# A change to a kernel

A Trainium2 kernel in raw Bass. Each change is traced through the code before it is run; then its result is given, and at the end why.

## The inputs

From the reference program:

~~~python
D_MODEL = 2048
BATCH = 1
SEQ = 512
DEPTH = 1
MLA_V_DIM = 128
MLA_HEADS = (D_MODEL // 2) // MLA_V_DIM
MLA_NOPE_DIM = 128
MLA_ROPE_DIM = 64
MLA_QK_DIM = MLA_NOPE_DIM + MLA_ROPE_DIM
Q_LORA_RANK = 512
KV_LORA_RANK = 512
ROPE_THETA = 10000.0
SWA_HEAD_DIM = 64
SWA_HEADS = (D_MODEL // 2) // SWA_HEAD_DIM
SWA_KV_HEADS = 2
SWA_GROUP = SWA_HEADS // SWA_KV_HEADS
WINDOW = 128
NUM_BUCKETS = 32
MAX_DISTANCE = 128
Q_BLOCK = 128
MIX_WIDTH = MLA_HEADS * MLA_V_DIM + SWA_HEADS * SWA_HEAD_DIM
D_FF = ((-(-8 * D_MODEL // 3)) + 255) // 256 * 256
IN_SIZES = (Q_LORA_RANK, KV_LORA_RANK, MLA_ROPE_DIM,
            SWA_HEADS * SWA_HEAD_DIM, SWA_KV_HEADS * SWA_HEAD_DIM, SWA_KV_HEADS * SWA_HEAD_DIM)
IN_WIDTH = sum(IN_SIZES)
RMS_EPS = 1e-6
NEG_INF = -1e30
kernel_name = "hymba_mla_swa_sink_t5_sandwich"
_drawn_inputs = setup_inputs
def setup_inputs(seed: int = 0) -> dict:
    key = jax.random.key(seed)
    ks = jax.random.split(key, 20)
    f32 = jnp.float32
    def w(k, shape, fan_in):
        return jax.random.normal(k, shape, f32) * fan_in ** -0.5
    def gain(k, shape):
        return 1.0 + 0.05 * jax.random.normal(k, shape, f32)
    x = jax.random.normal(ks[0], (BATCH, SEQ, D_MODEL), f32)
    positions = jnp.broadcast_to(jnp.arange(SEQ, dtype=jnp.int32)[None, :], (BATCH, SEQ))
    return {
        "x": x,
        "positions": positions,
        "g_mix_pre": gain(ks[1], (DEPTH, D_MODEL)),
        "w_in": w(ks[2], (DEPTH, D_MODEL, IN_WIDTH), D_MODEL),
        "g_cq": gain(ks[3], (DEPTH, Q_LORA_RANK)),
        "g_ckv": gain(ks[4], (DEPTH, KV_LORA_RANK)),
        "w_uq": w(ks[5], (DEPTH, Q_LORA_RANK, MLA_HEADS * MLA_QK_DIM), Q_LORA_RANK),
        "w_ukv": w(ks[6], (DEPTH, KV_LORA_RANK, MLA_HEADS * (MLA_NOPE_DIM + MLA_V_DIM)), KV_LORA_RANK),
        "sinks": 0.5 * jax.random.normal(ks[7], (DEPTH, SWA_HEADS), f32),
        "rel_bias": 0.5 * jax.random.normal(ks[8], (NUM_BUCKETS, SWA_HEADS), f32),
        "w_o": w(ks[9], (DEPTH, MIX_WIDTH, D_MODEL), MIX_WIDTH),
        "g_mix_post": gain(ks[10], (DEPTH, D_MODEL)),
        "g_ffn_pre": gain(ks[11], (DEPTH, D_MODEL)),
        "w_gate": w(ks[12], (DEPTH, D_MODEL, D_FF), D_MODEL),
        "w_up": w(ks[13], (DEPTH, D_MODEL, D_FF), D_MODEL),
        "w_down": w(ks[14], (DEPTH, D_FF, D_MODEL), D_FF),
        "g_ffn_post": gain(ks[15], (DEPTH, D_MODEL)),
    }
def setup_inputs(seed=0):
    import zlib
    import numpy as np
    out = dict(_drawn_inputs(seed))
    spreads = {}
    factors = {'sinks': 8.0}
    for name, (base, spread) in spreads.items():
        noise = np.random.default_rng([zlib.crc32(name.encode()), seed]).standard_normal(out[name].shape)
        drawn = base * np.exp(spread * noise) if base else spread * noise
        out[name] = __import__('jax').numpy.asarray(drawn.astype(out[name].dtype))
    for name, factor in factors.items():
        out[name] = (out[name] * factor).astype(out[name].dtype)
    return out
~~~

## The kernel

This version passes the check below. Parts that the changes do not touch are left out, as marked.

~~~python
import math
from contextlib import ExitStack
import numpy as np
import concourse.bass as bass
from concourse import mybir
F32 = mybir.dt.float32
F32R = mybir.dt.float32r
I32 = mybir.dt.int32
ALU = mybir.AluOpType
ACT = mybir.ActivationFunctionType
AX = mybir.AxisListType
P = 128
# ... lines 13 to 84 left out
def build(nc, x, positions, g_mix_pre, w_in, g_cq, g_ckv, w_uq, w_ukv, sinks, rel_bias, w_o,
          g_mix_post, g_ffn_pre, w_gate, w_up, w_down, g_ffn_post, buckets, inv_freq, out):
    ctx = ExitStack()
    with ctx:
# ... lines 89 to 464 left out
        S3_0, S2_0, S3_1, S4_0, S2_1, S4_1 = range(1, 7)
        SUMS_DONE = {(2, 0): S2_0, (2, 1): S2_1, (3, 0): S3_0, (3, 1): S3_1,
                     (4, 0): S4_0, (4, 1): S4_1}
# ... lines 468 to 868 left out
        def _(act):
# ... lines 870 to 1088 left out
            def x_squares(t):
                act.wait_ge(x1_ready, t + 1)
                act.wait_ge(o_sq, 8 if t < 2 else 16)
                for h in range(2):
                    act.wait_ge(sumsq_x, TB + 2 * t + h)
                    nc.scalar.activation(junk5[:, :], x1[t // 2][:, t % 2, 1024 * h:1024 * h + 1024], ACT.Square,
                                         accum_out=ss4[:, t, h:h + 1]).then_inc(sumsq_x, 1)
# ... lines 1096 to 1120 left out
            for i in range(O_PANELS):
                half, g, j, cb, kg = o_panel(i)
                if 2 <= i < O_PANELS - 2:
                    split_hi(Q_OUT + i + 2, (Q_OUT + i) % 2)
                    if j >= 6:
                        for t in range(2):
                            mix_square(half, cb, t)
                if i == 16:
                    root_of(0, 2, 4)
                if i in (18, 20):
                    x_squares(i // 2 - 9)
                if i in (20, 22):
                    x_copies(0, i // 2 - 10)
                if i in (22, 23):
                    x_form_hi((0, 5)[i - 22])
                if i in (26, 27):
                    split_early_hi(i - 26)
            def split_unit_hi(b, f_, v):
                u = unit_no(b, f_, v)
                if u >= 5:
                    act.wait_ge(u_done, u - 2)
                elif u == 2:
                    act.wait_ge(used, Q_FFN)
                else:
                    act.wait_ge(lo_ready, Q_FFN)
                if f_ == 1:
                    act.wait_ge(g_sum, t1_count(b, v // 2))
                elif f_ in (2, 3, 6):
                    if b == 0 and f_ != 2:
                        act.wait_ge({3: t3_in, 6: t4_in}[f_][v // 2], 16)
                    else:
                        act.wait_ge(g_sum, sums_before(b) + {2: 2, 3: 4, 6: 6}[f_] + v // 2 + 1)
                else:
                    act.wait_ge(*loaded(b, {0: "b11", 4: "b22", 5: "b21" if b else "b21 first"}[f_], v // 2))
                nc.scalar.activation(unit_place(u)[0][:, :, :], unit_source(b, f_, v), ACT.Copy).then_inc(u_hi, 1)
            def copy_p1(b):
                act.wait_ge(u_done, 28 * b + 4)
                if b:
                    act.wait_ge(h_tr, 4 * b - 1)
                else:
                    act.wait_ge(x1_out, 16 * TB)
                nc.scalar.activation(c_p1[:, :, :], product_bank(b, 0)[:, :, :], ACT.Copy).then_inc(p1_copied, 1)
            def silu(b, i):
                c, rows, _ = h_block(i)
                act.wait_ge(c_added, max(c_count(b, k) for k in (3, 4, 5, 6)[:i + 1]))
                act.wait_ge(x_rstd, 1)
                nc.scalar.activation(c[:, 0, 0:256], c[:, 0, 0:256], ACT.Silu, scale=rstd[:, 2 * rows:2 * rows + 1])
                nc.scalar.activation(c[:, 1, 0:256], c[:, 1, 0:256], ACT.Silu,
                                     scale=rstd[:, 2 * rows + 1:2 * rows + 2]).then_inc(c_silu, 1)
            def take_ht(b, i):
                act.wait_ge(h_tr, 4 * b + i + 1)
                if b:
                    act.wait_ge(h_lo, h_form(b - 1, 3 if i == 0 else 6) + 1)
                else:
                    act.wait_ge(x1_out, 16 * TB)
                nc.scalar.activation(ht[:, h_block(i)[2], :, :],
                                     pair_[(7 * b + 3 + i) % 4][:, 0, :].rearrange("p (j n) -> p j n", j=2),
                                     ACT.Copy).then_inc(ht_taken, 1)
            def form_of_h_hi(b, i):
                m = h_form(b, i)
                act.wait_ge(ht_taken, 4 * b + 4)
                if i in (0, 1, 2, 6):
                    act.wait_ge(h_sum, 4 * b + {0: 1, 1: 2, 2: 3, 6: 4}[i])
                place, stored = h_place(b, i)
                if (b < ROUNDS - 1 or i <= 0) and m >= 2:
                    act.wait_ge(stored, 16 * (m // 2))
                nc.scalar.activation(place[:, :, 0, :], h_source(i), ACT.Copy).then_inc(h_hi, 1)
            H_HI_AT = {(3, 1): 0, (3, 3): 1, (4, 2): 2, (5, 0): 3, (5, 3): 4, (6, 1): 5, (6, 2): 6}
            def first_units(pos, v0=0, v1=4):
                for v in range(v0, v1):
                    split_unit_hi(0, order(0)[pos], v)
            for t in range(2):
                mix_square(1, 2, t)
            for t in range(2):
                mix_square(1, 3, t)
            first_units(0, 0, 1)
            root_of(2, 3, 5)
            first_units(0, 1, 2)
            root_of(3, 4, 6)
            first_units(1, 0, 2)
            x_copies(1, 0)
            first_units(1, 2, 3)
            first_units(1, 3, 4)
# ... lines 1204 to 1214 stand in the diff
            x_squares(3)
            first_units(3, 1, 2)
            x_form_hi(3, 0)
            first_units(3, 2, 3)
            copy_p1(0)
            first_units(3, 3, 4)
            x_form_hi(3, 1)
            first_units(4, 0, 1)
            x_form_hi(4, 0)
            first_units(4, 1, 2)
            x_form_hi(4, 1)
            first_units(4, 2, 3)
            root_of(0, TB, 7)
            first_units(4, 3, 4)
            x_form_hi(6, 0)
            first_units(5, 0, 1)
            x_form_hi(6, 1)
            first_units(5, 1, 4)
            first_units(6, 0, 1)
            silu(0, 0)
            first_units(6, 1, 4)
            take_ht(0, 0)
            for b in range(1, ROUNDS):
                for f_ in range(7):
                    for v in range(4):
                        split_unit_hi(b, f_, v)
                        if (f_, v) == (1, 2):
                            copy_p1(b)
                        if (f_, v) == (5, 0):
                            silu(b, 0)
                        if (f_, v) == (6, 0):
                            take_ht(b, 0)
                        if (f_, v) == (6, 1):
                            silu(b, 1)
                        if (f_, v) == (0, 0):
                            if b == 1:
                                silu(0, 1)
                            silu(b - 1, 2)
                        if (f_, v) == (0, 1):
                            take_ht(b - 1, 1)
                        if (f_, v) == (1, 0):
                            take_ht(b - 1, 2)
                        if (f_, v) == (1, 1):
                            silu(b - 1, 3)
                        if (f_, v) == (2, 1):
                            take_ht(b - 1, 3)
                        if b > EXTRA and (f_, v) == (2, 2):
                            form_of_h_hi(b - 1, -1)
                        if (f_, v) in H_HI_AT:
                            form_of_h_hi(b - 1, H_HI_AT[f_, v])
            def form_hi(n):
                it, f_, c, cb, np_ = product(n)
                if n < 2:
                    act.wait_ge(u_done, 28 * ROUNDS - 8)
                elif n < 4:
                    act.wait_ge(u_lo, 28 * ROUNDS - 4)
                    act.wait_ge(g_sum, sums_before(ROUNDS))
                elif n == 14:
                    act.wait_ge(d_done, 12)
                else:
                    act.wait_ge(d_done, n - 3)
                if n == 15:
                    act.wait_ge(h_last_out[0], 16 * 4)
                if n == 16:
                    act.wait_ge(h_last_out[1], 16 * 2)
                    act.wait_ge(h_lo, forms_before(ROUNDS))
                if f_ in SUM_OF:
                    act.wait_ge(d_sum, 4 * it + SUM_OF[f_] + 1)
                elif f_ == 0:
                    act.wait_ge(b11_in, 16 * (it + 1))
                elif f_ == 4:
                    act.wait_ge(b22_in, 16 * (it + 1))
                else:
                    act.wait_ge(b21_in, 16 * (it + 1))
                nc.scalar.activation(ring(ring_hi, n), weights_form(f_, np_), ACT.Copy).then_inc(d_hi, 1)
            def product_copy(n):
                _, f_, _, cb, _ = product(n)
                act.wait_ge(d_done, n + 1)
                nc.scalar.activation(y_of(f_, cb), pair_[product_pair(n)][:, :, :], ACT.Copy).then_inc(d_copied, 1)
            def plain_hi(n):
# ... lines 1295 to 1350 left out
        def _(dve):
# ... lines 1352 to 1666 left out
            def x_sum_of(which):
                j = {S3_0: 0, S2_0: 0, S4_0: 0}.get(which, 1)
                a11, a12, a21, a22 = a11_raw(j), x_raw(4, j), x_raw(1, j), x_raw(6, j)
                s2, s3 = x_raw(2, j), x_raw(3, j)
                if which in (S3_0, S3_1):
                    dve.wait_ge(x_scaled, 16 + 8 * j + 8)
                    last = nc.vector.tensor_tensor(s3, a11, a21, ALU.subtract)
                elif which in (S2_0, S2_1):
                    dve.wait_ge(x_sum, (S3_0, S3_1)[j])
                    last = nc.vector.tensor_tensor(s2, a22, s3, ALU.subtract)
                else:
                    dve.wait_ge(x_sum, (S2_0, S2_1)[j])
                    last = nc.vector.tensor_tensor(a12, a12, s2, ALU.subtract)
                last.then_inc(x_sum, 1)
            def x_form_lo(f_, j=0):
                dve.wait_ge(x_hi, x_count(f_, j))
                if f_ in (0, 5):
                    raw_form = (x_a11 if f_ == 0 else x_a12)[:, :, :]
                    dst, hi = xf_lo[f_][:, :, :], f(xf_hi[f_][:, :, :])
                else:
                    a = slice(4 * j, 4 * j + 4)
                    raw_form, dst, hi = x_raw(f_, j), xf_lo[f_][:, a, :], f(xf_hi[f_][:, a, :])
                    if f_ != 1:
                        dve.wait_ge(x_sum, (S4_0, S4_1)[j])
                nc.vector.tensor_tensor(dst, raw_form, hi, ALU.subtract).then_inc(x_lo, 1)
# ... lines 1692 to 1697 left out
            def weight_sum(b, form, half):
                s1, s2, s3 = (w_slot[slot][half][:, :, :] for slot in slots(b))
                t1 = w_early[:, :, :] if (b, half) == (0, 1) else s2
                if form == 1:
                    dve.wait_ge(*loaded(b, "b11", half))
                    dve.wait_ge(*loaded(b, "b12", half))
                    nc.vector.tensor_tensor(t1, t1, s1, ALU.subtract).then_inc(g_sum, 1)
                elif form == 2:
                    dve.wait_ge(*loaded(b, "b22", half))
                    dve.wait_ge(u_lo, unit_no(b, 1, 2 * half + 1) + 1)
                    dve.wait_ge(g_sum, t1_count(b, half))
                    if (b, half) == (0, 0):
                        dve.wait_ge(used, Q_FFN)
                    a, c = (s3, t1) if b else (t1, s3)
                    nc.vector.tensor_tensor(s2, a, c, ALU.subtract).then_inc(g_sum, 1)
                elif form == 3:
                    dve.wait_ge(g_sum, sums_before(b) + half + 3)
                    dve.wait_ge(u_lo, unit_no(b, 0, 2 * half + 1) + 1)
                    nc.vector.tensor_tensor(s1, s2, s1, ALU.subtract).then_inc(g_sum, 1)
                else:
                    dve.wait_ge(*loaded(b, "b21", half))
                    dve.wait_ge(g_sum, sums_before(b) + half + 5)
                    dve.wait_ge(u_lo, unit_no(b, 2, 2 * half + 1) + 1)
                    nc.vector.tensor_tensor(s2, s1, s2, ALU.subtract).then_inc(g_sum, 1)
            mix_lo(1)
            for i in range(2, O_PANELS - 2):
                half, g, j, cb, kg = o_panel(i)
                split_lo(Q_OUT + i + 2, (Q_OUT + i) % 2)
                if i == 6:
                    dve.wait_ge(gpost_in, 16)
                if j >= 6:
                    for t in range(2):
                        mix_take(half, cb, t)
                if i == 16:
                    group_rstd(0, 2, 8, 4, 1, lambda: None)
                if i in (17, 18):
                    residual(i - 17)
                if i in (23, 24):
                    x_form_lo((0, 5)[i - 23])
                if i in (26, 27):
                    split_unit_lo(0, 0, i - 24)
                if i == 29:
                    weight_sum(0, 1, 1)
            def c_sum(b, k):
                p1, u, v, w = (t[:, :, :] for t in (c_p1, c_u, c_v, c_w))
                dst, a, f_ = ((u, p1, 2), (v, u, 1), (w, u, 3), (u, v, 3), (v, v, 4), (p1, p1, 5), (w, w, 6))[k]
                dve.wait_ge(u_done, unit_no(b, max(f_, 2) if b or f_ != 5 else 2, 3) + 1)
                if k == 0:
                    dve.wait_ge(p1_copied, b + 1)
                else:
                    dve.wait_ge(c_added, c_count(b, k) - 1)
                if b and k < 3:
                    dve.wait_ge(h_tr, 4 * b - 4 + (1, 2, 4)[k])
                turned = b == 0 and f_ in (2, 3)
                nc.vector.tensor_tensor(dst, a, product_bank(b, f_)[:, :, :],
                                        ALU.subtract if turned else ALU.add).then_inc(c_added, 1)
            def gate(b, i):
                c, rows, _ = h_block(i)
                dve.wait_ge(c_silu, 4 * b + i + 1)
                for t in range(2):
                    last = nc.vector.scalar_tensor_tensor(
                        out=c[:, t, 0:256], in0=c[:, t, 256:512], scalar=rstd[:, 2 * rows + t:2 * rows + t + 1],
                        in1=c[:, t, 0:256], op0=ALU.mult, op1=ALU.mult)
                last.then_inc(c_gated, 1)
            def form_of_h_sum(b, k):
                a11, a12, a21, a22 = (ht[:, m, :, :] for m in range(4))
                s3, s2 = h_s34[:, :, :], h_s2[:, :, :]
                if k == 0:
                    dve.wait_ge(ht_taken, 4 * b + 4)
                    dve.wait_ge(h_lo, forms_before(b))
                if k:
                    dve.wait_ge(h_sum, 4 * b + k)
                if k == 1 and b >= EXTRA:
                    dve.wait_ge(h_lo, h_form(b, -1) + 1)
                if k == 3:
                    dve.wait_ge(h_lo, h_form(b, 0) + 1)
                dst, a, c, op = ((s3, a11, a21, ALU.subtract), (a21, a21, a22, ALU.add), (s2, a22, s3, ALU.subtract),
                                 (s3, a12, s2, ALU.subtract))[k]
                nc.vector.tensor_tensor(dst, a, c, op).then_inc(h_sum, 1)
            def form_of_h_lo(b, i):
                m = h_form(b, i)
                dve.wait_ge(h_hi, m + 1)
                place, _ = h_place(b, i)
                nc.vector.tensor_tensor(place[:, :, 1, :], h_source(i), f(place[:, :, 0, :]),
                                        ALU.subtract).then_inc(h_lo, 1)
            H_LO_AT = {(3, 2): 0, (4, 0): 1, (4, 3): 2, (5, 1): 3, (6, 0): 4, (6, 2): 5, (6, 3): 6}
            def first_units(pos, v0=0, v1=4):
                for v in range(v0, v1):
                    split_unit_lo(0, order(0)[pos], v)
            mix_take(1, 2, 0)
            mix_take(1, 2, 1)
            def last_takes():
                mix_take(1, 3, 0)
                mix_take(1, 3, 1)
            group_rstd(2, 3, 15, 5, 2, last_takes)
            residual(2)
            group_rstd(3, 4, 16, 6, 3, lambda: first_units(0, 0, 1))
            residual(3)
            first_units(0, 1, 2)
            first_units(1, 0, 2)
            x_sum_of(S3_0)
            first_units(1, 2, 3)
            weight_sum(0, 1, 0)
            first_units(1, 3, 4)
# ... lines 1802 to 1813 stand in the diff
            x_sum_of(S4_1)
            weight_sum(0, 2, 1)
            first_units(3, 0, 1)
            x_form_lo(2, 1)
            first_units(3, 1, 2)
            first_units(3, 2, 3)
            x_form_lo(3, 0)
            first_units(3, 3, 4)
            first_units(4, 0, 1)
            x_form_lo(3, 1)
            first_units(4, 1, 2)
            x_form_lo(4, 0)
            dve.wait_ge(sumsq_x, 3 * TB)
            link(nc.vector.tensor_reduce(ssum, ss4[:, :, 0:2], AX.X, ALU.add))
            nc.vector.tensor_scalar(mean, ssum, 1.0 / D, EPS, ALU.mult, ALU.add).then_inc(mean_done, 1)
            first_units(4, 2, 3)
            c_sum(0, 0)
            c_sum(0, 1)
            first_units(4, 3, 4)
            c_sum(0, 5)
            x_form_lo(4, 1)
            first_units(5, 0, 1)
            x_form_lo(6, 0)
            dve.wait_ge(root_done, 7)
            inverse_root(mean, root, y0, yy, cc_, rstd).then_inc(x_rstd, 1)
            dve.wait_ge(x_rstd, 1)
            first_units(5, 1, 2)
            x_form_lo(6, 1)
            first_units(5, 2, 3)
            c_sum(0, 2)
            c_sum(0, 3)
            first_units(5, 3, 4)
            first_units(6, 0, 2)
            gate(0, 0)
            first_units(6, 2, 3)
            c_sum(0, 4)
            first_units(6, 3, 4)
            for b in range(1, ROUNDS):
                for f_ in range(7):
                    for v in range(4):
                        at = (f_, v)
                        split_unit_lo(b, f_, v)
                        if at in ((0, 0), (0, 2)):
                            weight_sum(b, 1, v // 2)
                        if at == (0, 1):
                            if b == 1:
                                gate(0, 1)
                            gate(b - 1, 2)
                        if at == (1, 0):
                            c_sum(b - 1, 6)
                        if at in ((1, 1), (1, 3)):
                            weight_sum(b, 2, v // 2)
                        if at == (1, 2):
                            gate(b - 1, 3)
                        if at in ((2, 0), (2, 2)):
                            weight_sum(b, 3, v // 2)
                        if b > EXTRA and at == (2, 3):
                            form_of_h_lo(b - 1, -1)
                        if at == (3, 0):
                            form_of_h_sum(b - 1, 0)
                            form_of_h_sum(b - 1, 1)
                        if at == (3, 1):
                            form_of_h_sum(b - 1, 2)
                        if at == (3, 2):
                            c_sum(b, 0)
                            c_sum(b, 1)
                        if at == (4, 2):
                            c_sum(b, 2)
                            c_sum(b, 3)
                        if at in ((5, 1), (5, 3)):
                            weight_sum(b, 6, v // 2)
                        if at == (5, 1):
                            gate(b, 0)
                        if at == (6, 0):
                            c_sum(b, 4)
                        if at == (6, 2):
                            gate(b, 1)
                        if at == (6, 3):
                            c_sum(b, 5)
                        if at in H_LO_AT:
# ... lines 1894 to 2485 left out
~~~

## The check

Each version is built for the chip and then run in the instruction-level simulator with its race detector on. The run must end, and the outputs must be finite and agree with the reference within bounds. A version can fail by a data race, a semaphore race, a deadlock, NaN or inf, wrong values, a read of memory that it has not written, or a refusal by the build. The simulator fills memory that was never written with NaN and refuses most reads of bytes that still belong to an earlier tile. The race detector takes semaphore waits and drains, with what follows from them, as order. Queue order serves between TensorE's matmuls and transposes, except in the row-tile case below; on another engine it does not order a compute instruction's write after an earlier compute instruction's read, whatever the distance. It also counts as data races, when nothing orders them, two engines on one PSUM bank and 32-partition quadrant, reads included; two matmuls from different row tiles of one tiling mode into one bank and quadrant; and two Pool instructions in which different Q7 cores both read or both write the same 16 partitions, the cores being counted from each operand's start partition. A wait on an engine's compute instruction covers its earlier compute instructions. Most reads of SBUF or PSUM bytes last written under another tensor's name are refused, padding included.

## Change 1, to the kernel above

~~~diff
--- before.py
+++ after.py
@@ -1204,11 +1204,10 @@
             x_copies(1, 1)
             first_units(2, 0, 1)
             x_form_hi(1, 0)
-            first_units(2, 1, 2)
+            first_units(2, 1, 3)
+            x_squares(2)
             x_form_hi(1, 1)
             x_form_hi(2, 0)
-            first_units(2, 2, 3)
-            x_squares(2)
             first_units(2, 3, 4)
             x_form_hi(2, 1)
             first_units(3, 0, 1)
@@ -1802,12 +1801,12 @@
             x_sum_of(S2_0)
             x_sum_of(S3_1)
             first_units(2, 0, 1)
+            weight_sum(0, 2, 0)
             x_form_lo(1, 0)
             first_units(2, 1, 2)
-            x_form_lo(1, 1)
-            weight_sum(0, 2, 0)
             x_sum_of(S4_0)
             first_units(2, 2, 3)
+            x_form_lo(1, 1)
             x_sum_of(S2_1)
             x_form_lo(2, 0)
             first_units(2, 3, 4)
~~~

### Trace

1. The diff, hunk by hunk.
- ACT hunk: `first_units(2, 1, 2)` and `first_units(2, 2, 3)` become `first_units(2, 1, 3)`. `x_squares(2)` now stands before `x_form_hi(1, 1)` and `x_form_hi(2, 0)`. Touched: u_hi, x_hi, sumsq_x, junk5, ss4.
- DVE hunk, first move: `weight_sum(0, 2, 0)` goes from after `first_units(2, 1, 2)` and `x_form_lo(1, 1)` to directly after `first_units(2, 0, 1)`. Touched: g_sum, u_lo, and slots s2 and s3 of half 0.
- DVE hunk, second move: `x_form_lo(1, 1)` goes after `x_sum_of(S4_0)` and `first_units(2, 2, 3)`. Touched: x_lo, x_sum, xf_lo[1].

2. ACT increment order. The x_form_hi calls still run (1,0), (1,1), (2,0), (2,1), so the x_hi counts keep their meaning. Units of position 2 still go v = 0, 1, 2, 3, so u_hi keeps its meaning. `x_squares(2)` waits x1_ready 3, o_sq 16, then sumsq_x TB+4 and TB+5. Its squares still come before `x_squares(3)`. x1_ready 3 appears to come from `residual(2)`, issued on DVE well before this hunk. No new ACT wait points at something later on DVE through this move.

3. ACT `first_units(2, 2, 3)` one place earlier: unit u = 10 waits `u_done >= u - 2` = 8, plus its source. Does unit 8 or less need x_form(1,1)? u_done 8 covers units 0 to 7, positions 0 and 1, whose x forms are issued earlier. That closes.

4. DVE x_sum order. Before: S2_0, S3_1, S4_0, S2_1, S4_1. After: the same. `S3_0, S2_0, S3_1, S4_0, S2_1, S4_1 ...` with `range(1, 7)` gives S4_0 = 4 and S2_1 = 5, which still hold. S4_0 writes `x_raw(4, 0)` and `x_form_lo(1, 1)` reads `x_raw(1, 1)`, a source that S2_1 only reads later through other tensors. x_lo order is (1,0), (1,1), (2,0), unchanged.

5. `weight_sum(0, 2, 0)`, form 2, half 0. Its waits are `loaded(0, "b22", 0)`, `dve.wait_ge(u_lo, unit_no(b, 1, 2 * half + 1) + 1)`, i.e. unit_no(0, 1, 1) + 1, then g_sum t1_count(0, 0), then `used` Q_FFN. It writes s2, and t1 is s2 for half 0, so the u_lo wait protects T1 until units v = 0 and 1 of form 1 are split. Question: has DVE issued those two splits at the new place?

6. The position of form 1 in `order(0)` is in omitted lines, so it has to come from printed ones. Can it be position 0? The early calls `split_unit_lo(0, 0, i - 24)` at i = 26, 27 do v = 2, 3 of form 0, and `first_units(0, 0, 1)`, `first_units(0, 1, 2)` supply the missing v = 0, 1. Position 0 is form 0. Can it be position 1? Form 1, v = 0 makes ACT wait `g_sum, t1_count(0, 0)`, supplied by `weight_sum(0, 1, 0)`. DVE issues that only after `first_units(1, 2, 3)`, so position 1 as form 1 would read half 0 of T1 before it exists. Hence form 1 stands at position 2 or later. The x order 0, 5, 1, 2, 3, 4, 6 matches position 2.

7. Counts. With form 1 at position 2, unit_no(0, 1, 1) = 4·2 + 1 = 9, and the wait is u_lo >= 10. Units split by DVE at the new place: two early, two in position 0, four in position 1, and `first_units(2, 0, 1)` one: nine. The body of split_unit_lo is left out, but `u_lo, 28 * ROUNDS - 4` fits one increment a unit. So u_lo stops at 9. The tenth comes from `first_units(2, 1, 2)`, which stands after the waiting instruction on the same in-order queue. In the old order ten had been issued, exactly enough. A later position for form 1 would only raise the number.

8. Could another engine supply the tenth? DVE's printed calls cover every unit's lo part in positions 0 to 6, so nothing printed does. DVE stops at this wait. ACT continues only until a wait on DVE, such as `x_form_hi(2, 1)` or g_sum for form 2 units, then stalls, and TensorE with it.

9. Weighing. The ACT hunk and the x_form_lo move close on unchanged counts. The moved sum waits for a split that its own queue issues afterwards, on every schedule. The wait also prevents the overwrite of T1, so no race is reached first. The forecast is a deadlock at `weight_sum(0, 2, 0)`: u_lo 9 against 10.

Verdict before the run: it deadlocks (chance of passing: 3 in 100).

### Result

The version deadlocked.

~~~text
DeadlockException: Deadlock detected!
simulate(): machine quiescent with 5 timeline(s) still parked — deadlock:
  Core 0: DVE waits for an instruction of its own.
  Core 0: DVE is stuck at I-5186 (EventSemaphore, just before kernel.py:1711): u_lo (Sem174) is 9 and must be >= 10. DVE I-5191 (TensorTensor, kernel.py:1695) would add 1, but comes 3 instructions after this wait, on the same engine; 298 more instructions would add to it.
  Core 0: SP is stuck at I-408 (DMACopy, kernel.py:637): u_lo (Sem174) is 9 and must be >= 18. DVE I-5191 (TensorTensor, kernel.py:1695) would add 1, but comes 3 instructions after I-5186, where DVE is stuck; 298 more instructions would add to it.
  Core 0: ACT is stuck at I-2183 (EventSemaphore, just before kernel.py:1155): u_done (Sem175) is 8 and must be >= 9. PE I-10884 (Matmult, kernel.py:2389) would add 1, but comes 12 instructions after I-10872, where PE is stuck; 299 more instructions would add to it.
  Core 0: PE is stuck at I-10872 (EventSemaphore, just before kernel.py:2387): x_lo (Sem164) is 2 and must be >= 3. DVE I-5189 (TensorTensor, kernel.py:1690) would add 1, but comes 2 instructions after I-5186, where DVE is stuck; 9 more instructions would add to it.
  Core 0: PL is stuck at I-1245 (DMACopy, kernel.py:852): g_sum (Sem165) is 2 and must be >= 3. DVE I-5187 (TensorTensor, kernel.py:1711) would add 1, but comes 1 instruction after I-5186, where DVE is stuck; 81 more instructions would add to it.
~~~

## Trying a fix

Step 7 found this fault: DVE I-5186, the wait before `weight_sum(0, 2, 0)`, needs u_lo 10 and finds 9; I-5191, three instructions later, adds the tenth. The sum must follow `first_units(2, 1, 2)`; directly after it still precedes `x_form_lo(1, 1)`, as intended.

~~~diff
--- before.py
+++ after.py
@@ -1802,7 +1802,7 @@
             x_sum_of(S3_1)
             first_units(2, 0, 1)
-            weight_sum(0, 2, 0)
             x_form_lo(1, 0)
             first_units(2, 1, 2)
+            weight_sum(0, 2, 0)
             x_sum_of(S4_0)
             first_units(2, 2, 3)
~~~

Ten splits now precede the sum, so its u_lo wait is met and T1 stays protected. `x_form_lo(1, 1)` still stands behind `first_units(2, 2, 3)`; ACT supplies that unit, and then x_hi, without needing the later split. The remaining risk is a left-out TensorE wait that relied on the old order of `x_form_lo(1, 1)` and that unit. The counts printed for x_lo and u_done suggest explicit waits, so a pass is likely. Chance of passing: 88 in 100.

The patched version passed the check.

The pass confirms that the sum's new place was the fault, and that the left-out TensorE waits tolerate the later `x_form_lo(1, 1)`, which the forecast could only suppose; the patched version was not run on a chip. The patch cures the fault. It gives up only the sum's lead over `x_form_lo(1, 0)` and `first_units(2, 1, 2)`; the ACT hunk and the later `x_form_lo(1, 1)` stay. No other printed place needs mending.

## Why change 1 failed

The rule comes from the message and the code: an in-order engine cannot meet a wait by its own later increment. Before the change it was the order of these lines alone that let the wait be met: the split stood ahead of the sum that waits for it. The Trainium skill's PSUM page calls the VectorE queue strict FIFO, so a chip would hang too (not run).

The trace in hindsight. The forecast was right and reached the real cause; step 7 decided it.

Step 8 is false where it says "ACT continues only until a wait on DVE, such as `x_form_hi(2, 1)`". ACT stopped on PE, at u_done >= 9 with 8 there. That is the `u - 2` wait of unit 11 in `first_units(2, 3, 4)`, which precedes `x_form_hi(2, 1)`. PE, not ACT, was waiting directly on DVE, for x_lo >= 3, as were the SP and PL queues, for u_lo and g_sum.

Step 6 inferred the position of form 1 without the left-out `order`, and step 7 inferred one increment per unit; the 9 and 10 in the message agree with both. Step 6 misnames one consequence: with form 1 at position 1 ACT would not read T1 too early, because the `g_sum` wait that the step itself quotes would hold it. Step 2 guessed that x1_ready comes from `residual(2)`; the message does not test that. Step 3 is wrong in saying that `first_units(2, 2, 3)` moves "one place earlier": it moves ahead of two calls, `x_form_hi(1, 1)` and `x_form_hi(2, 0)`. Its argument does not rest on that.

The patched version passed with the ACT hunk and the later `x_form_lo(1, 1)` in place, which bears out step 9 where it clears those two moves.

To carry over. When an instruction moves earlier on an in-order engine, take each count that the moved block waits for. Add the increments that the same engine has issued before the new place to those that other engines and DMAs can make without its later instructions, and compare the total with the threshold.
